# Mask and identity operands of the score matmuls moved from bf16 to float32r, with warm-up operands placed in the constants buffer

A Trainium2 kernel in raw Bass, reviewed for correctness before it was run.

## The reference

~~~python
import jax, jax.numpy as jnp
from jax import lax
import numpy as np
D_MODEL = 1024
BATCH = 1
SEQ = 256
DEPTH = 2
N_A_LAYERS = DEPTH // 2
N_B_LAYERS = DEPTH - N_A_LAYERS
NSA_HEADS = 16
NSA_HEAD_DIM = D_MODEL // NSA_HEADS
NSA_KV_GROUPS = 2
NSA_HEADS_PER_GROUP = NSA_HEADS // NSA_KV_GROUPS
NSA_KV_WIDTH = NSA_KV_GROUPS * NSA_HEAD_DIM
NSA_GATE_WIDTH = 3 * NSA_HEADS
NSA_IN_WIDTH = D_MODEL + 6 * NSA_KV_WIDTH + NSA_GATE_WIDTH
CMP_BLOCK = 32
CMP_STRIDE = 16
CMP_MLP_HIDDEN = 128
SLC_BLOCK = 64
SLC_TOPK = 16
WINDOW = 512
NSA_Q_BLOCK = 64
FORCE_BONUS = 1000.0
DIFF_HEADS = 8
DIFF_HEAD_DIM = D_MODEL // (2 * DIFF_HEADS)
DIFF_V_DIM = 2 * DIFF_HEAD_DIM
DIFF_Q_BLOCK = 128
ROPE_THETA = 500000.0
ROPE_FRACTION = 4
D_FF = 2816
DEEPNORM_ALPHA = (2 * DEPTH) ** 0.25
DEEPNORM_BETA = (8 * DEPTH) ** -0.25
NORM_EPS = 1e-5
NEG = -1e30
kernel_name = 'yoco_nsa_diffattn_macaron_deepnorm'
def partial_rope(x, positions):
    d = x.shape[-1]
    r = d // ROPE_FRACTION
    half = r // 2
    inv = ROPE_THETA ** (-jnp.arange(half, dtype=jnp.float32) * 2.0 / r)
    ang = positions.astype(jnp.float32)[:, None] * inv[None, :]
    cos = jnp.cos(ang)[:, None, :].astype(x.dtype)
    sin = jnp.sin(ang)[:, None, :].astype(x.dtype)
    x1 = x[..., :half]
    x2 = x[..., half:r]
    return jnp.concatenate([x1 * cos - x2 * sin, x1 * sin + x2 * cos, x[..., r:]], axis=-1)
def layer_norm(x, g, b):
    xf = x.astype(jnp.float32)
    mu = jnp.mean(xf, axis=-1, keepdims=True)
    var = jnp.mean(jnp.square(xf - mu), axis=-1, keepdims=True)
    return ((xf - mu) * lax.rsqrt(var + NORM_EPS) * g + b).astype(x.dtype)
def rms_norm(x, g):
    xf = x.astype(jnp.float32)
    return (xf * lax.rsqrt(jnp.mean(jnp.square(xf), axis=-1, keepdims=True) + NORM_EPS) * g).astype(x.dtype)
def post_norm(x, f, g, b):
    return layer_norm(DEEPNORM_ALPHA * x + f, g, b)
def swiglu(x, w_gate, w_up, w_down):
    return (jax.nn.silu(x @ w_gate) * (x @ w_up)) @ w_down
def compress(k, pos_emb, w1, b1, w2):
    B, S, G, Dh = k.shape
    n_c = (S - CMP_BLOCK) // CMP_STRIDE + 1
    idx = np.arange(n_c)[:, None] * CMP_STRIDE + np.arange(CMP_BLOCK)[None, :]
    blocks = k[:, idx] + pos_emb[:, None, :]
    blocks = jnp.swapaxes(blocks, 2, 3).reshape(B, n_c, G, CMP_BLOCK * Dh)
    return jax.nn.gelu(blocks @ w1 + b1) @ w2
def cmp_to_slc_matrix(n_c, n_sel):
    c0 = np.arange(n_c)[:, None] * CMP_STRIDE
    s0 = np.arange(n_sel)[None, :] * SLC_BLOCK
    ov = np.minimum(c0 + CMP_BLOCK, s0 + SLC_BLOCK) - np.maximum(c0, s0)
    return (np.clip(ov, 0, None) / CMP_BLOCK).astype(np.float32)
def nsa_mixer(x, w_in, pos_k, w1_k, b1_k, w2_k, pos_v, w1_v, b1_v, w2_v, w_out, positions):
    B, S, _ = x.shape
    H, G, Hg, Dh = NSA_HEADS, NSA_KV_GROUPS, NSA_HEADS_PER_GROUP, NSA_HEAD_DIM
    QB = NSA_Q_BLOCK
    proj = x @ w_in
    cuts = [int(c) for c in np.cumsum([D_MODEL] + [NSA_KV_WIDTH] * 6)]
    q, kc, vc, ks, vs, kw, vw, gates = jnp.split(proj, cuts, axis=-1)
    q = q.reshape(B, S, H, Dh) * (Dh ** -0.5)
    q_rot = partial_rope(q, positions)
    kv = lambda t: t.reshape(B, S, G, Dh)
    k_cmp = compress(kv(kc), pos_k, w1_k, b1_k, w2_k)
    v_cmp = compress(kv(vc), pos_v, w1_v, b1_v, w2_v)
    n_c = k_cmp.shape[1]
    n_sel = S // SLC_BLOCK
    k_blocks = partial_rope(kv(ks), positions).reshape(B, n_sel, SLC_BLOCK, G, Dh).transpose(0, 3, 1, 2, 4)
    v_blocks = kv(vs).reshape(B, n_sel, SLC_BLOCK, G, Dh).transpose(0, 3, 1, 2, 4)
    pad = ((0, 0), (WINDOW, 0), (0, 0), (0, 0))
    kw_pad = jnp.pad(partial_rope(kv(kw), positions), pad)
    vw_pad = jnp.pad(kv(vw), pad)
    cmp_end = jnp.asarray(np.arange(n_c) * CMP_STRIDE + CMP_BLOCK - 1)
    overlap = jnp.asarray(cmp_to_slc_matrix(n_c, n_sel))
    k_top = min(SLC_TOPK, n_sel)
    nqb = S // QB
    bi = jnp.arange(B)[:, None, None, None]
    gi = jnp.arange(G)[None, None, :, None]
    blk = jnp.arange(n_sel)
    def to_blocks(t):
        return jnp.moveaxis(t.reshape(B, nqb, QB, G, Hg, Dh), 1, 0)
    def step(args):
        qc, qr, i = args
        t = i * QB + jnp.arange(QB)
        vis = cmp_end[None, :] <= t[:, None]
        s = jnp.einsum('bqghd,bcgd->bqghc', qc, k_cmp).astype(jnp.float32)
        s = jnp.where(vis[None, :, None, None, :], s, NEG)
        p_cmp = jax.nn.softmax(s, axis=-1) * jnp.any(vis, axis=-1)[None, :, None, None, None]
        o_cmp = jnp.einsum('bqghc,bcgd->bqghd', p_cmp.astype(v_cmp.dtype), v_cmp)
        cur = t // SLC_BLOCK
        imp = jnp.einsum('bqghc,cn->bqgn', p_cmp, overlap)
        forced = (blk[None] == 0) | (blk[None] == cur[:, None]) | (blk[None] == cur[:, None] - 1)
        valid = blk[None] <= cur[:, None]
        imp = jnp.where(valid[None, :, None, :], imp + jnp.where(forced, FORCE_BONUS, 0.0)[None, :, None, :], NEG)
        _, sel = lax.top_k(imp, k_top)
        k_sel = k_blocks[bi, gi, sel]
        v_sel = v_blocks[bi, gi, sel]
        key_pos = sel[..., None] * SLC_BLOCK + jnp.arange(SLC_BLOCK)
        ok = key_pos <= t[None, :, None, None, None]
        s = jnp.einsum('bqghd,bqgnkd->bqghnk', qr, k_sel).astype(jnp.float32)
        s = jnp.where(ok[:, :, :, None], s, NEG)
        p = jax.nn.softmax(s.reshape(s.shape[:4] + (-1,)), axis=-1).reshape(s.shape)
        o_slc = jnp.einsum('bqghnk,bqgnkd->bqghd', p.astype(v_sel.dtype), v_sel)
        start = i * QB
        k_win = lax.dynamic_slice_in_dim(kw_pad, start, QB + WINDOW, axis=1)
        v_win = lax.dynamic_slice_in_dim(vw_pad, start, QB + WINDOW, axis=1)
        kpos = start - WINDOW + jnp.arange(QB + WINDOW)
        okw = (kpos[None] <= t[:, None]) & (kpos[None] > t[:, None] - WINDOW) & (kpos[None] >= 0)
        s = jnp.einsum('bqghd,bkgd->bqghk', qr, k_win).astype(jnp.float32)
        s = jnp.where(okw[None, :, None, None, :], s, NEG)
        p = jax.nn.softmax(s, axis=-1)
        o_win = jnp.einsum('bqghk,bkgd->bqghd', p.astype(v_win.dtype), v_win)
        return o_cmp, o_slc, o_win
    outs = lax.map(step, (to_blocks(q), to_blocks(q_rot), jnp.arange(nqb)))
    o_cmp, o_slc, o_win = [jnp.moveaxis(o, 0, 1).reshape(B, S, H, Dh) for o in outs]
    g = jax.nn.sigmoid(gates.reshape(B, S, 3, H))[..., None]
    o = g[:, :, 0] * o_cmp + g[:, :, 1] * o_slc + g[:, :, 2] * o_win
    return o.reshape(B, S, D_MODEL) @ w_out
def shared_kv(x, w_kv, positions):
    B, S, _ = x.shape
    k, v = jnp.split(x @ w_kv, [D_MODEL], axis=-1)
    k = k.reshape(B, S, 2, DIFF_HEADS, DIFF_HEAD_DIM)
    k1 = partial_rope(k[:, :, 0], positions)
    k2 = partial_rope(k[:, :, 1], positions)
    return k1, k2, v.reshape(B, S, DIFF_HEADS, DIFF_V_DIM)
def diff_mixer(x, k1, k2, v, w_q, lq1, lk1, lq2, lk2, subln_g, w_out, positions, lambda_init):
    B, S, _ = x.shape
    H, Dh, QB = DIFF_HEADS, DIFF_HEAD_DIM, DIFF_Q_BLOCK
    q = (x @ w_q).reshape(B, S, 2, H, Dh) * (Dh ** -0.5)
    q1 = partial_rope(q[:, :, 0], positions)
    q2 = partial_rope(q[:, :, 1], positions)
    lam = (jnp.exp(jnp.sum(lq1.astype(jnp.float32) * lk1.astype(jnp.float32)))
           - jnp.exp(jnp.sum(lq2.astype(jnp.float32) * lk2.astype(jnp.float32))) + lambda_init)
    nqb = S // QB
    to_blocks = lambda t: jnp.moveaxis(t.reshape(B, nqb, QB, H, Dh), 1, 0)
    kpos = jnp.arange(S)
    def step(args):
        q1b, q2b, i = args
        t = i * QB + jnp.arange(QB)
        mask = (kpos[None, :] <= t[:, None])[None, None]
        def attn_map(qb, k):
            s = jnp.einsum('bqhd,bkhd->bhqk', qb, k).astype(jnp.float32)
            return jax.nn.softmax(jnp.where(mask, s, NEG), axis=-1)
        a = attn_map(q1b, k1) - lam * attn_map(q2b, k2)
        return jnp.einsum('bhqk,bkhe->bqhe', a.astype(v.dtype), v)
    o = lax.map(step, (to_blocks(q1), to_blocks(q2), jnp.arange(nqb)))
    o = jnp.moveaxis(o, 0, 1).reshape(B, S, H, DIFF_V_DIM)
    o = rms_norm(o, subln_g) * (1.0 - lambda_init)
    return o.reshape(B, S, D_MODEL) @ w_out
def setup_inputs(seed: int = 0) -> dict:
    key = jax.random.key(seed)
    ks = jax.random.split(key, 32)
    f32 = jnp.float32
    nrm = lambda k, shape, scale: jax.random.normal(k, shape, f32) * scale
    D, F, Dh = D_MODEL, D_FF, NSA_HEAD_DIM
    L_flat = CMP_BLOCK * Dh
    return {
        'x': nrm(ks[0], (BATCH, SEQ, D), 1.0),
        'ffn1_w_gate': nrm(ks[1], (DEPTH, D, F), D ** -0.5),
        'ffn1_w_up': nrm(ks[2], (DEPTH, D, F), D ** -0.5),
        'ffn1_w_down': nrm(ks[3], (DEPTH, F, D), F ** -0.5 * DEEPNORM_BETA),
        'ffn2_w_gate': nrm(ks[4], (DEPTH, D, F), D ** -0.5),
        'ffn2_w_up': nrm(ks[5], (DEPTH, D, F), D ** -0.5),
        'ffn2_w_down': nrm(ks[6], (DEPTH, F, D), F ** -0.5 * DEEPNORM_BETA),
        'ln_g': 1.0 + nrm(ks[7], (DEPTH, 3, D), 0.02),
        'ln_b': nrm(ks[8], (DEPTH, 3, D), 0.02),
        'a_w_in': nrm(ks[9], (N_A_LAYERS, D, NSA_IN_WIDTH), D ** -0.5),
        'a_cmp_pos_k': nrm(ks[10], (N_A_LAYERS, CMP_BLOCK, Dh), 0.02),
        'a_cmp_w1_k': nrm(ks[11], (N_A_LAYERS, L_flat, CMP_MLP_HIDDEN), L_flat ** -0.5),
        'a_cmp_b1_k': nrm(ks[12], (N_A_LAYERS, CMP_MLP_HIDDEN), 0.02),
        'a_cmp_w2_k': nrm(ks[13], (N_A_LAYERS, CMP_MLP_HIDDEN, Dh), CMP_MLP_HIDDEN ** -0.5),
        'a_cmp_pos_v': nrm(ks[14], (N_A_LAYERS, CMP_BLOCK, Dh), 0.02),
        'a_cmp_w1_v': nrm(ks[15], (N_A_LAYERS, L_flat, CMP_MLP_HIDDEN), L_flat ** -0.5),
        'a_cmp_b1_v': nrm(ks[16], (N_A_LAYERS, CMP_MLP_HIDDEN), 0.02),
        'a_cmp_w2_v': nrm(ks[17], (N_A_LAYERS, CMP_MLP_HIDDEN, Dh), CMP_MLP_HIDDEN ** -0.5),
        'a_w_out': nrm(ks[18], (N_A_LAYERS, D, D), D ** -0.5 * DEEPNORM_BETA),
        'b_w_kv_shared': nrm(ks[19], (D, 2 * D), D ** -0.5),
        'b_w_q': nrm(ks[20], (N_B_LAYERS, D, D), D ** -0.5),
        'b_lambda_q1': nrm(ks[21], (N_B_LAYERS, DIFF_HEAD_DIM), 0.1),
        'b_lambda_k1': nrm(ks[22], (N_B_LAYERS, DIFF_HEAD_DIM), 0.1),
        'b_lambda_q2': nrm(ks[23], (N_B_LAYERS, DIFF_HEAD_DIM), 0.1),
        'b_lambda_k2': nrm(ks[24], (N_B_LAYERS, DIFF_HEAD_DIM), 0.1),
        'b_subln_g': 1.0 + nrm(ks[25], (N_B_LAYERS, DIFF_V_DIM), 0.02),
        'b_w_out': nrm(ks[26], (N_B_LAYERS, D, D), D ** -0.5 * DEEPNORM_BETA),
    }
def reference(x, ffn1_w_gate, ffn1_w_up, ffn1_w_down, ffn2_w_gate, ffn2_w_up, ffn2_w_down,
              ln_g, ln_b, a_w_in, a_cmp_pos_k, a_cmp_w1_k, a_cmp_b1_k, a_cmp_w2_k,
              a_cmp_pos_v, a_cmp_w1_v, a_cmp_b1_v, a_cmp_w2_v, a_w_out,
              b_w_kv_shared, b_w_q, b_lambda_q1, b_lambda_k1, b_lambda_q2, b_lambda_k2,
              b_subln_g, b_w_out):
    S = x.shape[1]
    positions = jnp.arange(S)
    k1 = k2 = v = None
    for layer in range(DEPTH):
        x = post_norm(x, 0.5 * swiglu(x, ffn1_w_gate[layer], ffn1_w_up[layer], ffn1_w_down[layer]),
                      ln_g[layer, 0], ln_b[layer, 0])
        if layer < N_A_LAYERS:
            mix = nsa_mixer(x, a_w_in[layer], a_cmp_pos_k[layer], a_cmp_w1_k[layer], a_cmp_b1_k[layer],
                            a_cmp_w2_k[layer], a_cmp_pos_v[layer], a_cmp_w1_v[layer], a_cmp_b1_v[layer],
                            a_cmp_w2_v[layer], a_w_out[layer], positions)
        else:
            j = layer - N_A_LAYERS
            lambda_init = 0.8 - 0.6 * float(np.exp(-0.3 * layer))
            mix = diff_mixer(x, k1, k2, v, b_w_q[j], b_lambda_q1[j], b_lambda_k1[j], b_lambda_q2[j],
                             b_lambda_k2[j], b_subln_g[j], b_w_out[j], positions, lambda_init)
        x = post_norm(x, mix, ln_g[layer, 1], ln_b[layer, 1])
        x = post_norm(x, 0.5 * swiglu(x, ffn2_w_gate[layer], ffn2_w_up[layer], ffn2_w_down[layer]),
                      ln_g[layer, 2], ln_b[layer, 2])
        if layer == N_A_LAYERS - 1:
            k1, k2, v = shared_kv(x, b_w_kv_shared, positions)
    return x
_drawn_inputs = setup_inputs
def setup_inputs(seed=0):
    import zlib
    import numpy as np
    out = dict(_drawn_inputs(seed))
    spreads = {}
    factors = {'a_cmp_pos_k': 23.298,
     'a_cmp_w1_k': 2.775,
     'a_cmp_b1_k': 64.0,
     'a_cmp_w2_k': 2.895,
     'a_cmp_pos_v': 8.0,
     'a_cmp_b1_v': 8.0,
     'b_lambda_q1': 8.0,
     'b_lambda_k1': 8.0,
     'b_subln_g': 27.523}
    for name, (base, spread) in spreads.items():
        noise = np.random.default_rng([zlib.crc32(name.encode()), seed]).standard_normal(out[name].shape)
        drawn = base * np.exp(spread * noise) if base else spread * noise
        out[name] = __import__('jax').numpy.asarray(drawn.astype(out[name].dtype))
    for name, factor in factors.items():
        out[name] = (out[name] * factor).astype(out[name].dtype)
    return out
~~~

## The kernel before

This version passed the check below.

Parts that the change does not touch are left out, as marked.

~~~python
from contextlib import ExitStack
import concourse.bass as bass
from concourse import mybir
F32 = mybir.dt.float32
F32R = mybir.dt.float32r
BF16 = mybir.dt.bfloat16
ALU = mybir.AluOpType
ACT = mybir.ActivationFunctionType
AX = mybir.AxisListType
P = 128
SEQ, D, FF, DEPTH = 256, 1024, 2816, 2
TOKS = SEQ // P
KT = D // P
FT = FF // P
NSA_HEADS, NSA_GROUPS, DH = 16, 2, 64
CMP_BLOCK, CMP_STRIDE, HID = 32, 16, 128
N_CMP = (SEQ - CMP_BLOCK) // CMP_STRIDE + 1
SLC_BLOCK, SLC_TOPK, WINDOW = 64, 16, 512
DIFF_HEADS, DIFF_V = 8, 128
ROT = DH // 4
KV_COLS = 6 * NSA_GROUPS * DH + 3 * NSA_HEADS
ALPHA = (2 * DEPTH) ** 0.25
EPS = 1e-5
NEG = -1e30
LAMBDA_INIT = 0.8 - 0.6 * 0.7408182206817179
assert SEQ // SLC_BLOCK <= SLC_TOPK and SEQ <= WINDOW
assert TOKS == 2 and KT == 8
C_COS, C_SIN, C_CMP, C_ANY, C_HEAD, C_COLS = 0, 32, 64, 96, 98, 106
KC, VC, KS, VS, KW, VW, GT = 0, 128, 256, 384, 512, 640, 768
SLOTS = 4
UNIT = 2048
G_FULL = FF // 512
HALF = FF - 512 * G_FULL
UNITS_GU = 4 * G_FULL + 2
UNITS_DOWN = FT // 2
UNITS_FFN = UNITS_GU + UNITS_DOWN
DOWN_GROUPS = [[0, 1, 2], [3, 4, 5, 6], [7, 8, 9, 10]]
assert HALF == 256 and DOWN_GROUPS[-1][-1] == UNITS_DOWN - 1
STAGES = ["ffn0", "nsa_in", "nsa_out", "ffn1", "kv", "ffn2", "diff_q", "diff_out", "ffn3"]
STAGE_UNITS = {"nsa_in": 8, "nsa_out": 4, "kv": 8, "diff_q": 4, "diff_out": 4}
STAGE_UNITS.update({f"ffn{i}": UNITS_FFN for i in range(4)})
NORM_OF = {"ffn0": 0, "nsa_out": 1, "ffn1": 2, "ffn2": 3, "diff_out": 4, "ffn3": 5}
# ... lines 43 to 52 left out
NSA_JOBS, NSA_TURNS = attention_jobs(NSA_HEADS // 2)
DIFF_JOBS, DIFF_TURNS = attention_jobs(DIFF_HEADS // 2)
TILE0_DONE = {"nsa": (14, 15), "diff": (7, 9)}
DIFF_NORM_STEP = {0: 6, 1: 8, 2: 12}
OUT_LOW_STEPS = {8: (0,), 9: (1, 2), 10: (3,), 11: (4, 5), 12: (6,), 13: (7,)}
DIFF_OUT_STEPS = {9: (0,), 10: (1,), 11: (2,), 12: (3,), 13: (4,)}
PCT_STEPS = (3, 7)
COMPRESSED_SHARE_STEPS = (2, 13)
SECOND_COMPRESSED = {2: range(0, 3), 3: range(3, 6), 4: range(6, 8)}
LATE_PARTS = {"nsa": {6: (0,), 9: (1,), 11: (2,), 13: (3,)}}
DIFF_EARLY = [("kr", tok, part) for tok in range(TOKS) for part in range(4)] + [("qr", 0, 0), ("qr", 0, 1)]
DIFF_LATE = {0: ((("qr", 0, 2),), (("qr", 0, 3),)), 2: ((("qr", 1, 0),), (("qr", 1, 1),)),
             6: ((("qr", 1, 2),), (("qr", 1, 3),))}
DIFF_QUERY_STEPS = {0: (4, 5), 1: (6,), 2: (7,)}
# ... lines 67 to 130 left out
UNIT_OF, FILL_OF, TURN_OF, SPLIT_OF = count_events()
# ... lines 132 to 138 left out
N_UNITS = UNIT_OF["ffn3"] + UNITS_FFN
SUMS_FFN = 2 * (G_FULL - 1) + 1
# ... lines 141 to 148 left out
        return 4, KV_COLS - 512
    return 4, 512
def build_program(nc, x_in, x_turned, const, squares_in, w_gate_up, w_downs, ln_g, ln_b, w_in, w_out_a,
                  cmp_pos, cmp_w1, cmp_b1, cmp_w2, w_kv, w_q, lambdas, subln_g, w_out_b, out):
    with ExitStack() as ctx:
        def sb(name, shape, dt=F32, scope=ctx):
            return scope.enter_context(nc.sbuf_tensor(name, shape, dt))
        def sem(name):
            return ctx.enter_context(nc.semaphore(name))
        raw = sb("raw", [P, SLOTS, UNIT])
        w_hi = sb("w_hi", [P, SLOTS, UNIT], F32R)
        w_lo = sb("w_lo", [P, SLOTS, UNIT], F32R)
        x = sb("x", [P, TOKS, D])
        y = sb("y", [P, TOKS, D])
        xt = sb("xt", [P, 2, KT, SEQ], F32R)
        xt_hi, xt_lo = xt[:, 0], xt[:, 1]
        norm_gb = sb("norm_gb", [P, 2, D])
        probs = norm_gb[:].rearrange("p a c -> p (a c)")[:, 0:1536].rearrange("p (j c) -> p j c", j=3)
        w1k = norm_gb[:].rearrange("p a (b h) -> p (a b) h", h=HID)
        cst = sb("cst", [P, C_COLS])
        id_r = sb("id_r", [P, P + DH], F32R)
        id_bf = sb("id_bf", [P, P], BF16)
        diag_bf = sb("diag_bf", [P, P], BF16)
        pos_sb = sb("pos_sb", [P, 2, CMP_BLOCK // 2])
        b1_sb = sb("b1_sb", [P, 2])
        w2_sb = sb("w2_sb", [P, 2, DH])
        w2k2 = sb("w2k2", [P, 2, DH])
        lam_in = sb("lam_in", [P, 4, DH])
        lam = sb("lam", [P, 4])
        sub_g = sb("sub_g", [P, 1])
        half_pow = sb("half_pow", [P, 4])
        stats = sb("stats", [P, 3, 6])
        mean_var = sb("mean_var", [P, TOKS, 2])
        total = sb("total", [P, TOKS, 4])
        rstd = sb("rstd", [P, TOKS, 2])
        rope_a = sb("rope_a", [P, 16, ROT])
        rope_b = sb("rope_b", [P, 16, ROT])
        neg_max = sb("neg_max", [P, 3, 4])
        sums = sb("sums", [P, TOKS, 2, NSA_HEADS])
        share = sb("share", [P, 2, NSA_HEADS])
        rms = sb("rms", [P, 3, 4, 4])
        late = ExitStack()
        with late:
            k_nat = sb("k_nat", [P, TOKS, D], scope=late)
# ... lines 193 to 218 left out
        lam_pr = y[:, 0, 0:2 * DH].rearrange("p (a d) -> p a d", d=DH)
        squares = y[:, 1, 0:2 * P]
        sil = y[:, :, 0:512]
        h_nat = y[:, :, 512:1024]
# ... lines 223 to 238 left out
        acc = ctx.enter_context(nc.psum_tensor("acc", [P, 4, 512], F32))
        trb = ctx.enter_context(nc.psum_tensor("trb", [P, 2, 512], F32))
        aux = ctx.enter_context(nc.psum_tensor("aux", [P, 2, 512], F32))
        half_gate, half_up = [aux[:]], [acc[:, 0:2]]
        full_gate, full_up = [trb[:], acc[:, 0:2]], [aux[:], acc[:, 2:4]]
        score_bank = [acc[:, 0], acc[:, 1], aux[:, 0]]
        diff_bank = [(acc[:, 0], acc[:, 1], aux[:, 0], aux[:, 1])[i % 4 if i < 8 else 2 + i % 2] for i in range(12)]
        const_in = sem("const_in")
        squares_landed = sem("squares_landed")
# ... lines 248 to 254 left out
        turned_hi = sem("turned_hi")
        warm_ready = sem("warm_ready")
        out_hi = sem("out_hi")
        half_query_full = sem("half_query_full")
# ... lines 259 to 266 left out
        half_ready = sem("half_ready")
        acc_free = sem("acc_free")
        silu_done = sem("silu_done")
        gate_summed = sem("gate_summed")
# ... lines 271 to 276 left out
        tr_hi = sem("tr_hi")
        tr_free = [sem(f"tr_free{bank}") for bank in range(2)]
        beside_hi = sem("beside_hi")
        beside_ready = sem("beside_ready")
# ... lines 281 to 285 left out
        rstd_ready = sem("rstd_ready")
        masks_ready = sem("masks_ready")
        rope_done = sem("rope_done")
        hid_full = sem("hid_full")
# ... lines 290 to 295 left out
        cexp_done = sem("cexp_done")
        gate_exp = sem("gate_exp")
        score_full = sem("score_full")
        max_ready = sem("max_ready")
        exp_done = sem("exp_done")
        turn_full = sem("turn_full")
        cmp_out = sem("cmp_out")
        turn_read = sem("turn_read")
        cmp_read = sem("cmp_read")
        turn_mixed = sem("turn_mixed")
        lam_sum = sem("lam_sum")
        lam_exp = sem("lam_exp")
        dve_step = sem("dve_step")
        pool_step = sem("pool_step")
        maps_joined = sem("maps_joined")
        rms_ready = sem("rms_ready")
        squares_summed = sem("squares_summed")
        rms_pow = sem("rms_pow")
        out_done = sem("out_done")
        ident = id_r[:, 0:P].bitcast(F32)
        swap = id_r[:, DH:DH + P]
        cos2 = cst[:, C_COS:C_COS + 32].rearrange("p (t r) -> p t r", t=TOKS)
        sin2 = cst[:, C_SIN:C_SIN + 32].rearrange("p (t r) -> p t r", t=TOKS)
        cmp_mask = cst[:, C_CMP:C_CMP + 32].rearrange("p (t c) -> p t c", t=TOKS)
        def weights(buf, n):
            k, c = unit_shape(n)
            return buf[:, n % SLOTS, 0:k * c].rearrange("p (k c) -> p k c", k=k)
        def rows(w, r0, k, c0, c):
            return w[r0:r0 + k * P, c0:c0 + c].rearrange("(k p) c -> p k c", p=P)
        def bc(ap, *shape):
            return ap.broadcast_to(list(shape))
        def filled(eng, stage, g, tok):
            if tok == 0:
                eng.wait_ge(tile0_full, TILE0_FILLS[stage, g])
            else:
                eng.wait_ge(unit_used, units_through(stage, g))
        block = ctx.enter_context(nc.Block())
        @block.sync
        def _(sp):
            def load_x(tok):
                sp.dma_start(x[:, tok, :], x_in[tok * P:(tok + 1) * P, :]).then_inc(x_landed[tok], 16)
            def load(n, src, freed=None):
                if freed is not None:
# ... lines 339 to 342 left out
            def load_ffn(stage):
# ... lines 344 to 354 left out
                def first_group():
# ... lines 356 to 360 left out
                    for j in range(4):
# ... lines 362 to 365 left out
                        if j == 1:
                            sp.dma_start(squares, squares_in).then_inc(squares_landed, 16)
                if stage == "ffn0":
                    first_group()
                else:
                    group(0, True)
                for half in range(2):
                    load(n0 + 4 + half, rows(w_gate_up[i], half * 512, 4, 2 * full, 512))
                with sp.Fori(1, G_FULL) as g:
                    group(g, False)
                if stage == "ffn0":
                    for tok in range(TOKS):
# ... lines 378 to 406 left out
        def _(pool):
# ... lines 408 to 412 left out
            pool.wait_ge(unit_used, 8)
            pool.dma_start(cst[:], const).then_inc(const_in, 16)
            for dst, src in ((pos_sb[:], cmp_pos.rearrange("b p l -> p b l")), (b1_sb[:], cmp_b1),
                             (w2_sb[:], cmp_w2.rearrange("b h d -> h b d")),
# ... lines 417 to 467 left out
            for tok in range(TOKS):
                pool.wait_ge(acc_free, FILL_OF["nsa_in", 0, tok] + 1)
                link(rotate(heads_of(kv_a, tok, KS, 2), tok, 2))
                ins = rotate(heads_of(kv_a, tok, KW, 2), tok, 2)
                ins.then_inc(rope_done, 1)
                pool.wait_ge(rope_done, tok + 1)
            for tok in range(TOKS):
                pool.wait_ge(acc_free, FILL_OF["nsa_in", 1, tok] + 1)
                pool.wait_ge(tr_full, TURN_OF["q", tok, 1] + 1)
                if tok:
# ... lines 478 to 484 left out
            for tok in range(TOKS):
                pool.wait_ge(acc_free, FILL_OF["kv", 0, tok] + 1)
                if tok:
                    pool.wait_ge(rope_done, 5)
# ... lines 489 to 501 left out
            def rotate_queries(tok, half):
                if half == 0:
                    pool.wait_ge(half_query_out, tok + 1)
                else:
                    pool.wait_ge(acc_free, FILL_OF["diff_q", 0, tok] + 1)
                pool.wait_ge(rope_done, 6 + 2 * tok + half)
                rotate(heads_of(dq, tok, half * 512, 8), tok, 8).then_inc(rope_done, 1)
# ... lines 509 to 536 left out
        def _(act):
# ... lines 538 to 576 left out
            def ffn_stage(stage, pending):
# ... lines 578 to 590 left out
                if stage == "ffn0":
                    act.wait_ge(unit_used, n0 + 2)
                    act.wait_ge(masks_ready, 2)
                    silu(0)
                    silu(1)
# ... lines 596 to 680 left out
            def duplicate(tok):
                act.wait_ge(acc_free, FILL_OF["nsa_in", 0, tok] + 1)
                for j, c in enumerate((KC, VC)):
                    src = kv_a[:, tok, c:c + 2 * DH].rearrange("p (g d) -> p g d", d=DH).unsqueeze(2)
# ... lines 685 to 701 left out
            for j in range(2):
                copy_turned(("ks", j), nks[:, 1, j].rearrange("p g (t c) -> p (g t) c", c=P))
            act.wait_ge(acc_free, FILL_OF["nsa_in", 0, 1] + 1)
            for tok in range(TOKS):
                ins = act.activation(gate[:, tok, :], kv_a[:, tok, GT:GT + 48], ACT.Exp, scale=-1.0)
# ... lines 707 to 785 left out
        def _(dve):
# ... lines 787 to 826 left out
            def norm(stage, tok, meanwhile=None):
# ... lines 828 to 833 left out
                dve.scalar_tensor_tensor(y[:, tok, :], x[:, tok, :], ALPHA,
                                         acc[:, 2 * tok:2 * tok + 2].rearrange("p a c -> p (a c)"),
                                         ALU.mult, ALU.add, accum_out=total[:, tok, 0:1]).then_inc(acc_free, 1)
                dve.wait_ge(acc_free, e + 1)
                link(dve.tensor_scalar(total[:, tok, 1:2], total[:, tok, 0:1], 1.0 / D, None, ALU.mult))
                dve.tensor_scalar(total[:, tok, 2:3], total[:, tok, 1:2], -1.0, None, ALU.mult).then_inc(mean_ready, 1)
# ... lines 840 to 847 left out
            def ffn_stage(stage, pending):
                n0, i0, s0 = UNIT_OF[stage], TOKS * int(stage[3]), SUMS_FFN * int(stage[3])
                pending()
                def gated(tok):
                    dve.wait_ge(silu_done, i0 + tok + 1)
                    dve.scalar_tensor_tensor(h_nat[:, tok], sil[:, tok], 0.5, acc[:, 2 * tok + 1], ALU.mult,
                                             ALU.mult).then_inc(acc_free, 1)
                def summed(to, pairs, done):
                    for part, banks in enumerate(pairs):
# ... lines 857 to 920 left out
            def last_norm():
# ... lines 922 to 930 left out
                filled(dve, "ffn3", "down", tok)
                ins = dve.tensor_tensor(y[:, tok, 768:1024], y[:, tok, 768:1024], aux[:, 0, 0:256], ALU.add)
                link(ins)
                ins = dve.bn_stats(stats[:, 2, :], y[:, tok, 768:1024])
# ... lines 935 to 946 left out
            def out_stage(stage):
                n = UNIT_OF[stage] + 4
                norm(stage, 0)
                split_units(n, n + 1)
                x_low(stage, 0)
                split_units(n + 1, n + 3)
                norm(stage, 1, lambda: split_units(n + 3, n + 4))
            def maxima(jobs, i, base, bank):
                _, tok, heads, _ = jobs[i]
                maps = 2 * len(heads)
                dve.wait_ge(score_full, base + i + 1)
                dve.tensor_reduce(neg_max[:, i % 3, 0:maps], bank.rearrange("p (m k) -> p m k", m=maps), AX.X, ALU.max,
                                  negate=True).then_inc(max_ready, 1)
            def split_piece(j, k):
                part = slice(k * 512, (k + 1) * 512)
                dve.wait_ge(piece_hi, 4 * j + k + 1)
                dve.tensor_tensor(w_lo[:, j, part], raw[:, j, part], w_hi[:, j, part].bitcast(F32),
                                  ALU.subtract).then_inc(piece_lo, 1)
            def turned_low(part):
                kts = slice(2 * part, 2 * part + 2)
                dve.wait_ge(turned_hi, part + 1)
                dve.tensor_tensor(xt_lo[:, kts], x_raw[:, kts], xt_hi[:, kts].bitcast(F32), ALU.subtract)
            dve.memset(diag_bf[:], 1.0).then_inc(warm_ready, 1)
            for j in range(4):
                for k in range(4):
                    if j < 2 and k % 2 == 0:
                        turned_low(2 * j + k // 2)
                    split_piece(j, k)
                dve.wait_ge(piece_lo, 4 * (j + 1))
                dve.sem_inc(lo_ready, 1)
                if j == 2:
                    dve.wait_ge(squares_landed, 16)
                    dve.wait_ge(unit_used, 1)
                    dve.tensor_copy(id_r[:, 0:P], squares[:, 0:P])
                    dve.tensor_copy(id_r[:, P:P + DH], squares[:, 0:DH]).then_inc(masks_ready, 1)
                    dve.tensor_copy(id_bf[:], squares[:, 0:P]).then_inc(acc_free, 1)
                    dve.tensor_copy(diag_bf[:], squares[:, P:2 * P]).then_inc(masks_ready, 1)
            ffn_stage("ffn0", lambda: None)
            n0 = UNIT_OF["nsa_in"]
            x_low("ffn0", 1)
            dve.wait_ge(small_in, 80)
            dve.wait_ge(const_in, 16)
            dve.tensor_copy(w2k2[:, 0, :], w2_sb[:, 0, :])
            dve.tensor_copy(w2k2[:, 1, :], w2_sb[:, 0, :])
            dve.memset(hid_rep[:], 0.0)
            link(dve.memset(kcb[:], 0.0))
            for tok in range(TOKS):
                filled(dve, "nsa_in", 0, tok)
                dve.tensor_copy(kv_a[:, tok, :], acc[:, 2 * tok:2 * tok + 2].rearrange("p a c -> p (a c)")[
                    :, 0:KV_COLS]).then_inc(acc_free, 1)
                split_units(n0 + 4 + 2 * tok, n0 + 6 + 2 * tok)
            for b in range(2):
                if b:
                    for k in range(2):
                        split_beside(k)
                t = TURN_OF["kc", b]
                dve.wait_ge(tr_full, t + 1)
                for g in range(NSA_GROUPS):
                    for r in range(2):
                        rr = slice(r * DH, (r + 1) * DH)
                        lanes = trb[rr, t % 2, g * SEQ:(g + 1) * SEQ].rearrange("p (c l r) -> p c l r", l=8, r=2)
                        for a in range(2):
                            ins = dve.tensor_tensor(
                                blk[rr, b, 8 * a:8 * a + 8, g * N_CMP:(g + 1) * N_CMP],
                                lanes[:, a:a + N_CMP, :, r].rearrange("p c l -> p l c"),
                                bc(pos_sb[rr, b, 8 * a:8 * a + 8].unsqueeze(2), DH, 8, N_CMP), ALU.add)
                ins.then_inc(tr_free[t % 2], 1)
            def queries_out(tok):
                filled(dve, "nsa_in", 1, tok)
                dve.tensor_scalar(nq[:, tok, :], acc[:, 2 * tok:2 * tok + 2].rearrange("p a c -> p (a c)"),
                                  DH ** -0.5, None, ALU.mult).then_inc(acc_free, 1)
            def copy_queries(tok):
                for part in range(2):
# ... lines 1020 to 1028 left out
            for r in range(2):
                rr = slice(r * DH, (r + 1) * DH)
                ins = dve.tensor_copy(kcb[rr, :, r, 0:N_CMP],
                                      aux[rr, 0, 64:64 + 2 * N_CMP].rearrange("p (g c) -> p g c", g=2))
            ins.then_inc(cmp_ready, 1)
            dve.wait_ge(cmp_full, 2)
            heads8 = cst[:, C_HEAD:C_HEAD + 8].unsqueeze(2)
            for g in range(NSA_GROUPS):
                ins = dve.tensor_tensor(vcb[:, g], bc(aux[:, 1, 64 + g * DH:64 + (g + 1) * DH].unsqueeze(1), P, 8, DH),
                                        bc(heads8, P, 8, DH), ALU.mult)
            ins.then_inc(cmp_ready, 1)
# ... lines 1040 to 1045 left out
            def compressed_shift(tok):
                dve.wait_ge(cs_full, tok + 1)
                dve.tensor_tensor(cs[:, tok], aux[:, tok, 0:256].rearrange("p (h c) -> p h c", c=16),
                                  bc(cmp_mask[:, tok:tok + 1, :], P, NSA_HEADS, 16), ALU.add).then_inc(cs_copied, 1)
                dve.wait_ge(cs_copied, tok + 1)
                link(dve.tensor_reduce(cmax[:, tok, :], cs[:, tok], AX.X, ALU.max))
                dve.tensor_tensor(cs[:, tok], cs[:, tok], bc(cmax[:, tok, :].unsqueeze(2), P, NSA_HEADS, 16),
                                  ALU.subtract).then_inc(cs_shifted, 1)
            def copy_compressed(tok):
# ... lines 1055 to 1135 left out
            def diff_queries_out(tok, half):
# ... lines 1137 to 1143 left out
                dve.tensor_scalar(dq[:, tok, half * 512:(half + 1) * 512], acc[:, 2 * tok + half], DH ** -0.5, None,
                                  ALU.mult).then_inc(acc_free if half else half_query_out, 1)
            split_beside(4)
            diff_queries_out(0, 0)
# ... lines 1148 to 1196 left out
            def diff_norm(turn):
# ... lines 1198 to 1200 left out
                dve.tensor_tensor(to.rearrange("p (k d) -> p k d", d=DIFF_V), o.rearrange("p (k d) -> p k d", d=DIFF_V),
                                  bc(rms[:, 2, turn, :].unsqueeze(2), P, 4, DIFF_V), ALU.mult).then_inc(turn_mixed, 1)
            for i, sc, tr, pv in job_steps(DIFF_JOBS):
                if sc:
# ... lines 1205 to 1228 left out
        def _(pe):
# ... lines 1230 to 1255 left out
            def run_units(tok, n0, js, emit, ready=None, between=None, inner=None):
# ... lines 1257 to 1265 left out
                return ins
            def turn_blocks(t, bank, blocks, wait):
                if wait is not None:
                    pe.wait_ge(tr_free[bank], wait)
                for j, b in enumerate(blocks):
                    ins = pe.transpose(trb[:, bank, j * P:(j + 1) * P], b, ident)
# ... lines 1272 to 1284 left out
            def open_acc(e):
                if e >= 2:
                    pe.wait_ge(acc_free, e - 1)
            def finish(tok, ins):
                if tok == 0:
# ... lines 1290 to 1311 left out
            def first_groups(n0, e0):
                for j in range(4):
                    if j == 3:
                        pe.wait_ge(masks_ready, 2)
                    hi, lo = weights(w_hi, n0 + j), weights(w_lo, n0 + j)
                    for k, toks in ([(k, range(TOKS)) for k in range(4)] if j < 3 else
# ... lines 1318 to 1331 left out
            def ffn_stage(stage, turn_rest, operand, next_x):
                n0, e0, s0 = UNIT_OF[stage], FILL_OF[stage, "first", 0], SUMS_FFN * int(stage[3])
                def turn_h(tok):
                    pe.wait_ge(acc_free, e0 + tok + 1)
                    turn(("h", stage, tok), [h_nat[:, tok, j * P:(j + 1) * P] for j in range(4)])
                if stage == "ffn0":
                    first_groups(n0, e0)
                    pe.wait_ge(acc_free, e0 + 1)
                else:
                    group(0, e0, n0, range(4), columns_unit, None, (*operand, 0), {3: {1: turn_rest}})
# ... lines 1342 to 1344 left out
                for half in range(2):
# ... lines 1346 to 1349 left out
                    pe.wait_ge(lo_ready, n0 + 4 + half + 1)
                    wide_unit(n0 + 4 + half, half, [aux[:, 0], aux[:, 1], acc[:, 0], acc[:, 1]])
                for tok in range(TOKS):
                    copied("h", stage, tok)
                with pe.Fori(1, G_FULL) as g:
                    for j in range(4):
# ... lines 1356 to 1362 left out
                        def second_banks():
                            pe.wait_ge(up_summed, s0 + 1)
                        wide_unit(n, j % 2, [bank[:, b] for bank in (full_gate, full_up)[j // 2] for b in range(2)],
                                  second_banks if j == 0 else None)
                emit = rows_unit(ht_hi, ht_lo, FT)
# ... lines 1368 to 1391 left out
            def last_quarters(n, j):
                hi, lo = weights(w_hi, n), weights(w_lo, n)
                for quarter, bank in enumerate((acc[:, 3, 0:256], aux[:, 0, 0:256])):
                    cols = slice(512 + quarter * 256, 768 + quarter * 256)
                    if quarter:
                        pe.wait_ge(stats_ready, 2 * NORM_OF["ffn3"] + 1)
                    for k in range(2):
                        kt = 2 * j + k
                        ins = three(bank, ht_hi[:, kt, P:2 * P], ht_lo[:, kt, P:2 * P], hi[:, k, cols], lo[:, k, cols],
                                    quarter == 1 and k == 0, k == 1)
                    if quarter == 0:
                        ins.then_inc(half_full, 1)
                return ins
            def nsa_out_stage():
                n0, e = UNIT_OF["nsa_out"], FILL_OF["nsa_out", 0, 0]
                emit = rows_unit(xt_hi, xt_lo, KT)
                def turn_o():
                    pe.wait_ge(turn_mixed, len(NSA_TURNS))
                    turn_wide(("x", "nsa_o", 1), nq[:, 1, :])
                pe.wait_ge(exp_done, len(NSA_JOBS))
                group(0, e, n0, range(4), emit, {3: turn_o}, ("x", "nsa_o", 0))
                group(1, e + 1, n0, range(4), emit, {2: lambda: turn_x("nsa_out", 0)}, ("x", "nsa_o", 1))
            def masks(maps):
                return diag_bf[:].unsqueeze(1).broadcast_to([P, maps, P])
            def scores(jobs, i, bank, q_t, key_t):
                _, tok, heads, _ = jobs[i]
                width = P * (tok + 1)
                maps = [(h, m) for h in heads for m in range(2)]
                if tok == 0:
                    pe.matmul(bank.rearrange("p (m c) -> p m c", c=P), id_bf[:], masks(4), start=True, stop=False)
                for k, (h, m) in enumerate(maps):
                    for part in range(2):
                        ins = pe.matmul(bank[:, k * width:(k + 1) * width], q_t(h, m)[:, tok * P:(tok + 1) * P],
                                        key_t(h, m, part)[:, 0:width], start=(tok == 1 and k == 0 and part == 0),
                                        stop=(tok == 0 and part == 1 and k == len(maps) - 1))
                if tok == 1:
                    ins = pe.matmul(bank.rearrange("p (m c) -> p m c", m=2)[:, :, P:2 * P], id_bf[:], masks(2),
                                    start=False, stop=True)
                ins.then_inc(score_full, 1)
            def turn_p(kind, i, base):
                pe.wait_ge(exp_done, base + i + 1)
                turn(("p", kind, i), [probs[:, i % 3, j * P:(j + 1) * P] for j in range(4)])
            def values(kind, jobs, j, v_of, width, first, per_turn):
                turn_no, tok, heads, last = jobs[j]
                if j == 3 or ends_turn_at(jobs, j - 1):
                    first(turn_no)
                copied("p", kind, j)
                k = 0
                for h in heads:
                    for m in range(2):
                        for kb in range(tok + 1):
                            ins = pe.matmul(acc[:, 2 + m, (h % per_turn) * width:(h % per_turn + 1) * width],
                                            turned_probs[:, j % 2, k * P:(k + 1) * P], v_of(h, m, kb), start=(kb == 0),
                                            stop=(kb == tok))
                            k += 1
                if last:
                    ins.then_inc(turn_full, 1)
            def warm_up(n):
                for _ in range(n):
                    pe.matmul(aux[:, 0, 0:P], diag_bf[:], diag_bf[:], start=True, stop=True)
            pe.wait_ge(warm_ready, 1)
            warm_up(40)
            ffn_stage("ffn0", lambda: None, ("x", "start"), True)
            n0 = UNIT_OF["nsa_in"]
            def turn_kc(b):
                pe.wait_ge(k_dup, 2)
                turn(("kc", b), [y[:, tok, b * 256 + g * P:b * 256 + (g + 1) * P] for g in range(NSA_GROUPS)
                                 for tok in range(TOKS)])
            def turn_kr(m):
                pe.wait_ge(beside_ready, 2)
                turn(("kr", m), [beside[tok][:, 2 * m + g].rearrange("p s d -> p (s d)").bitcast(F32)
                                 for g in range(NSA_GROUPS) for tok in range(TOKS)])
            def swap_halves(name, of, src):
                t = TURN_OF[name]
                copied(*of)
                pe.wait_ge(tr_free[t % 2], t // 2)
                pe.matmul(trb[:, t % 2], swap, src, start=True, stop=True).then_inc(tr_full, 1)
            def hidden(b, k, of):
                if k == 0:
                    copied("kc", b)
                    pe.wait_ge(w1_in, 32)
                w = w1k if b == 0 else w1v[:]
                pairs = CMP_BLOCK // 2
                for pair in range(k * pairs // of, (k + 1) * pairs // of):
                    ins = pe.matmul(aux[:, b, 0:2 * N_CMP], w[:, pair, :], blk[:, b, pair, :], start=(pair == 0),
                                    stop=(pair == pairs - 1))
                if k == of - 1:
                    ins.then_inc(hid_full, 1)
            def second_layer():
                pe.wait_ge(hid_ready, 1)
                pe.matmul(aux[:, 0, 64:64 + 2 * N_CMP], w2k2[:].rearrange("p r d -> p (r d)"), hid[:, 0, :],
                          start=True, stop=True).then_inc(cmp_full, 1)
                pe.wait_ge(cmp_ready, 1)
                for g in range(NSA_GROUPS):
                    ins = pe.matmul(aux[:, 1, 64 + g * DH:64 + (g + 1) * DH],
                                    hid_rep[:, g].rearrange("p h c -> p (h c)"), w2_sb[:, 1, :], start=True, stop=True)
                ins.then_inc(cmp_full, 1)
            def turn_q(tok):
                pe.wait_ge(acc_free, FILL_OF["nsa_in", 1, tok] + 1)
                turn_wide(("q", tok), nq[:, tok, :])
            def turn_heads(name, tok, part, k):
# ... lines 1493 to 1495 left out
            def compressed_scores(tok, pairs=range(NSA_HEADS // 2)):
# ... lines 1497 to 1501 left out
                for pair in pairs:
                    ins = pe.matmul(aux[:, tok, pair * 32:(pair + 1) * 32], nqt[:, pair, tok * P:(tok + 1) * P],
                                    kcb[:, pair // 4].rearrange("p r c -> p (r c)"), start=True, stop=True)
                if pairs[-1] == NSA_HEADS // 2 - 1:
                    ins.then_inc(cs_full, 1)
# ... lines 1507 to 1520 left out
            def nsa_first(turn_no):
# ... lines 1522 to 1525 left out
                    pe.wait_ge(cs_copied, 2)
                if g == 0:
                    copied("pc", tok)
                pe.matmul(aux[:, 1], pct[:, 2 * tok + g, :], vcb[:, g].rearrange("p h d -> p (h d)"), start=True,
                          stop=True).then_inc(cmp_out, 1)
                if turn_no:
                    pe.wait_ge(turn_read, turn_no)
            pe.wait_ge(masks_ready, 2)
            pe.wait_ge(acc_free, e + 3)
            def nsa_scores(i):
                if i < 8 and i % 2 == 0:
                    copied("qr", "nsa", 0, i // 2)
                if 8 <= i < 24 and i % 4 == 0:
                    copied("qr", "nsa", 1, i // 4 - 2)
                if i >= 3:
                    pe.wait_ge(exp_done, i - 2)
                both_maps(i)
            def both_maps(i):
                _, tok, heads, _ = NSA_JOBS[i]
                bank = score_bank[i % 3]
                if tok == 0:
                    pe.matmul(bank.rearrange("p (m c) -> p m c", c=P), id_bf[:], masks(4), start=True, stop=False)
                for k, h in enumerate(heads):
                    both = bank[:, 2 * k * P:2 * (k + 1) * P] if tok == 0 else bank
                    both = both.rearrange("p (m c) -> p m c", m=2)
                    for part in range(2):
                        ins = pe.matmul(both, nqs[:, h, tok * P:(tok + 1) * P],
                                        nks[:, part, :, h // 8, 0:P * (tok + 1)], start=(tok == 1 and part == 0),
                                        stop=(tok == 0 and part == 1 and h == heads[-1]))
                if tok == 1:
                    ins = pe.matmul(both[:, :, P:2 * P], id_bf[:], masks(2), start=False, stop=True)
                ins.then_inc(score_full, 1)
            for i, sc, tr, pv in job_steps(NSA_JOBS):
                if i == 0:
                    for m in range(2):
                        copied("ks", m)
                if i == 2:
                    pe.wait_ge(cs_copied, 1)
                if sc and not ends_turn_at(NSA_JOBS, pv - 2):
                    nsa_scores(i)
                if i == 0:
                    turn_q(1)
                if i in SECOND_COMPRESSED:
                    compressed_scores(1, SECOND_COMPRESSED[i])
                if tr:
                    turn_p("nsa", i - 2, 0)
                if i in PCT_STEPS:
                    tok = PCT_STEPS.index(i)
                    pe.wait_ge(cexp_done, tok + 1)
                    turn(("pc", tok), [cs[:, tok, 8 * g:8 * g + 8].rearrange("p h c -> p (h c)") for g in range(NSA_GROUPS)])
                for part in LATE_PARTS["nsa"].get(i, ()):
                    turn_heads(("qr", "nsa"), 1, part, 3)
# ... lines 1578 to 1587 left out
            nsa_out_stage()
            ffn_stage("ffn1", lambda: turn_x("nsa_out", 1), ("x", "nsa_out"), True)
            n0, e = UNIT_OF["kv"], FILL_OF["kv", 0, 0]
            group(0, e, n0, range(4), columns_unit, None, ("x", "ffn1", 0), {3: {2: lambda: turn_x("ffn1", 1)}})
            group(1, e + 1, n0, range(4), columns_unit, None, ("x", "ffn1", 1))
            group(0, e + 2, n0 + 4, range(4), columns_unit)
            group(1, e + 3, n0 + 4, range(4), columns_unit)
            ffn_stage("ffn2", lambda: None, ("x", "ffn1"), True)
            n0, e = UNIT_OF["diff_q"], FILL_OF["diff_q", 0, 0]
            def diff_turn(name, tok, part):
# ... lines 1598 to 1627 left out
            def diff_values(j):
# ... lines 1629 to 1631 left out
                elif DIFF_JOBS[j - 1][3] and turn_no == 1:
                    pe.wait_ge(acc_free, e + 2)
                elif DIFF_JOBS[j - 1][3]:
                    pe.wait_ge(turn_mixed, len(NSA_TURNS) + turn_no - 1)
# ... lines 1636 to 1658 left out
            for i, sc, tr, pv in job_steps(DIFF_JOBS):
# ... lines 1660 to 1665 left out
                if i == 0:
                    pe.wait_ge(acc_free, e + 1)
                if sc:
                    if i >= 8:
# ... lines 1670 to 1701 left out
def constants():
# ... lines 1703 to 1709 left out
    for tok in range(TOKS):
        a = np.tile(ang[tok * P:(tok + 1) * P], (1, 2))
# ... lines 1712 to 1719 left out
def kernel(**inputs):
# ... lines 1721 to 1725 left out
    def dram(name, a):
        a = np.ascontiguousarray(a)
        arrays[name] = a
        return nc.dram_tensor(name, a.shape, mybir.dt.from_np(a.dtype), kind="ExternalInput").ap()
# ... lines 1730 to 1741 left out
    args = [
# ... lines 1743 to 1760 left out
        nc.dram_tensor("out", (SEQ, D), F32, kind="ExternalOutput").ap(),
# ... lines 1762 to 1766 left out
~~~

## The change

The causal mask is added to the attention scores by a matmul of an identity with a mask tile. The change feeds that matmul from the float32r identity that already exists for transposes and from a new float32r mask tile, so that the separate bf16 identity and its copy go away. The 40 warm-up matmuls no longer borrow the mask tile. They read ones from the first 64 columns of `cst`, viewed as bf16, before the constants are loaded there. The accumulator release that rode on the dropped copy becomes a plain semaphore increment.

~~~diff
--- before.py
+++ after.py
@@ -166,10 +166,9 @@
         probs = norm_gb[:].rearrange("p a c -> p (a c)")[:, 0:1536].rearrange("p (j c) -> p j c", j=3)
         w1k = norm_gb[:].rearrange("p a (b h) -> p (a b) h", h=HID)
         cst = sb("cst", [P, C_COLS])
         id_r = sb("id_r", [P, P + DH], F32R)
-        id_bf = sb("id_bf", [P, P], BF16)
-        diag_bf = sb("diag_bf", [P, P], BF16)
+        diag_r = sb("diag_r", [P, P], F32R)
         pos_sb = sb("pos_sb", [P, 2, CMP_BLOCK // 2])
         b1_sb = sb("b1_sb", [P, 2])
         w2_sb = sb("w2_sb", [P, 2, DH])
         w2k2 = sb("w2k2", [P, 2, DH])
@@ -313,8 +312,9 @@
         rms_pow = sem("rms_pow")
         out_done = sem("out_done")
         ident = id_r[:, 0:P].bitcast(F32)
         swap = id_r[:, DH:DH + P]
+        warm = cst[:, 0:P // 2].bitcast(BF16)
         cos2 = cst[:, C_COS:C_COS + 32].rearrange("p (t r) -> p t r", t=TOKS)
         sin2 = cst[:, C_SIN:C_SIN + 32].rearrange("p (t r) -> p t r", t=TOKS)
         cmp_mask = cst[:, C_CMP:C_CMP + 32].rearrange("p (t c) -> p t c", t=TOKS)
         def weights(buf, n):
@@ -965,9 +965,9 @@
             def turned_low(part):
                 kts = slice(2 * part, 2 * part + 2)
                 dve.wait_ge(turned_hi, part + 1)
                 dve.tensor_tensor(xt_lo[:, kts], x_raw[:, kts], xt_hi[:, kts].bitcast(F32), ALU.subtract)
-            dve.memset(diag_bf[:], 1.0).then_inc(warm_ready, 1)
+            dve.memset(warm, 1.0).then_inc(warm_ready, 1)
             for j in range(4):
                 for k in range(4):
                     if j < 2 and k % 2 == 0:
                         turned_low(2 * j + k // 2)
@@ -978,10 +978,10 @@
                     dve.wait_ge(squares_landed, 16)
                     dve.wait_ge(unit_used, 1)
                     dve.tensor_copy(id_r[:, 0:P], squares[:, 0:P])
                     dve.tensor_copy(id_r[:, P:P + DH], squares[:, 0:DH]).then_inc(masks_ready, 1)
-                    dve.tensor_copy(id_bf[:], squares[:, 0:P]).then_inc(acc_free, 1)
-                    dve.tensor_copy(diag_bf[:], squares[:, P:2 * P]).then_inc(masks_ready, 1)
+                    dve.tensor_copy(diag_r[:], squares[:, P:2 * P]).then_inc(masks_ready, 1)
+                    dve.sem_inc(acc_free, 1)
             ffn_stage("ffn0", lambda: None)
             n0 = UNIT_OF["nsa_in"]
             x_low("ffn0", 1)
             dve.wait_ge(small_in, 80)
@@ -1411,22 +1411,22 @@
                 pe.wait_ge(exp_done, len(NSA_JOBS))
                 group(0, e, n0, range(4), emit, {3: turn_o}, ("x", "nsa_o", 0))
                 group(1, e + 1, n0, range(4), emit, {2: lambda: turn_x("nsa_out", 0)}, ("x", "nsa_o", 1))
             def masks(maps):
-                return diag_bf[:].unsqueeze(1).broadcast_to([P, maps, P])
+                return diag_r[:].unsqueeze(1).broadcast_to([P, maps, P])
             def scores(jobs, i, bank, q_t, key_t):
                 _, tok, heads, _ = jobs[i]
                 width = P * (tok + 1)
                 maps = [(h, m) for h in heads for m in range(2)]
                 if tok == 0:
-                    pe.matmul(bank.rearrange("p (m c) -> p m c", c=P), id_bf[:], masks(4), start=True, stop=False)
+                    pe.matmul(bank.rearrange("p (m c) -> p m c", c=P), id_r[:, 0:P], masks(4), start=True, stop=False)
                 for k, (h, m) in enumerate(maps):
                     for part in range(2):
                         ins = pe.matmul(bank[:, k * width:(k + 1) * width], q_t(h, m)[:, tok * P:(tok + 1) * P],
                                         key_t(h, m, part)[:, 0:width], start=(tok == 1 and k == 0 and part == 0),
                                         stop=(tok == 0 and part == 1 and k == len(maps) - 1))
                 if tok == 1:
-                    ins = pe.matmul(bank.rearrange("p (m c) -> p m c", m=2)[:, :, P:2 * P], id_bf[:], masks(2),
+                    ins = pe.matmul(bank.rearrange("p (m c) -> p m c", m=2)[:, :, P:2 * P], id_r[:, 0:P], masks(2),
                                     start=False, stop=True)
                 ins.then_inc(score_full, 1)
             def turn_p(kind, i, base):
                 pe.wait_ge(exp_done, base + i + 1)
@@ -1447,9 +1447,9 @@
                 if last:
                     ins.then_inc(turn_full, 1)
             def warm_up(n):
                 for _ in range(n):
-                    pe.matmul(aux[:, 0, 0:P], diag_bf[:], diag_bf[:], start=True, stop=True)
+                    pe.matmul(aux[:, 0, 0:P], warm, warm, start=True, stop=True)
             pe.wait_ge(warm_ready, 1)
             warm_up(40)
             ffn_stage("ffn0", lambda: None, ("x", "start"), True)
             n0 = UNIT_OF["nsa_in"]
@@ -1543,18 +1543,18 @@
             def both_maps(i):
                 _, tok, heads, _ = NSA_JOBS[i]
                 bank = score_bank[i % 3]
                 if tok == 0:
-                    pe.matmul(bank.rearrange("p (m c) -> p m c", c=P), id_bf[:], masks(4), start=True, stop=False)
+                    pe.matmul(bank.rearrange("p (m c) -> p m c", c=P), id_r[:, 0:P], masks(4), start=True, stop=False)
                 for k, h in enumerate(heads):
                     both = bank[:, 2 * k * P:2 * (k + 1) * P] if tok == 0 else bank
                     both = both.rearrange("p (m c) -> p m c", m=2)
                     for part in range(2):
                         ins = pe.matmul(both, nqs[:, h, tok * P:(tok + 1) * P],
                                         nks[:, part, :, h // 8, 0:P * (tok + 1)], start=(tok == 1 and part == 0),
                                         stop=(tok == 0 and part == 1 and h == heads[-1]))
                 if tok == 1:
-                    ins = pe.matmul(both[:, :, P:2 * P], id_bf[:], masks(2), start=False, stop=True)
+                    ins = pe.matmul(both[:, :, P:2 * P], id_r[:, 0:P], masks(2), start=False, stop=True)
                 ins.then_inc(score_full, 1)
             for i, sc, tr, pv in job_steps(NSA_JOBS):
                 if i == 0:
                     for m in range(2):
~~~

## The check

The check is the build for the chip, then a run in the instruction-level simulator with its race detector on. The run must end, and the outputs must be finite and agree with the reference within bounds. The ways it can end:

A. it passes
B. a data race: two accesses to the same memory (SBUF, PSUM or DRAM) that nothing orders, a PSUM bank conflict among them
C. a semaphore race: a wait that different increments can meet, or an increment or clear that is not ordered with a wait and can change what the wait sees
D. deadlock or hang: instructions wait on each other for ever, whether the build finds the cycle, the simulator stops, or the run times out
E. NaN or inf turns up in an output or on the way
F. wrong values: finite, but they differ from the reference by more than the check allows
G. a read of memory that was never written or still holds another tile's data, or an access out of bounds
H. the build refuses the kernel: no space, an operand or instruction that the hardware rules do not allow, or a check of the builder such as low-precision accumulation
I. the chip stops the program with an error

## The review, before the run

**Reuse of `cst` by the warm-up (largest new hazard).** Three parties touch the first 256 bytes of each row.
- DVE writes them with `dve.memset(warm, 1.0).then_inc(warm_ready, 1)`.
- PE reads them in `warm_up(40)`, after `pe.wait_ge(warm_ready, 1)`.
- The Pool queue overwrites them with `pool.dma_start(cst[:], const)`.

The DMA stands behind `pool.wait_ge(unit_used, 8)`. PE raises `unit_used` as it finishes weight units, all of them after the warm-up in its program. The Trainium skill's TensorE page says matmuls start and complete in program order, so the chain memset, warm-up, unit 8, DMA is closed. The old code relied on the same argument with a tighter bound: it overwrote `diag_bf` after `unit_used` 1. Readers of `cos2`, `cmp_mask` and the head columns need the DMA anyway, and it covers all 106 columns, so no ones survive.

**The bf16 view.** `cst[:, 0:P // 2].bitcast(BF16)` is 64 fp32 columns, 256 bytes, so 128 bf16 columns. That matches the 128x128 output `aux[:, 0, 0:P]`. The other visible bitcasts keep the element size, so this one depends on the builder rescaling the last dimension. If it did not, the shapes would disagree at build.

**`acc_free`.** The old first increment rode on the `id_bf` copy; the new one is `dve.sem_inc(acc_free, 1)`. The count is unchanged, so every `FILL_OF` threshold keeps its meaning. `turn_h` waits for `e0 + tok + 1` and must mean `gated(tok)`, so the numbering already includes this initial increment. A sequencer increment may fire before the preceding copy finishes, but nobody needs `acc_free` as proof of that copy: the tiles are announced by `masks_ready`. The next visible increment on DVE is `gated(0)`, behind `silu_done`, which follows in program order. `dve.sem_inc(lo_ready, 1)` is a precedent for the call.

**`masks_ready` and `squares`.** It still reaches exactly 2: one on the second `id_r` copy and one on the `diag_r` copy, which is now the last reader of `squares`. `squares` lies in `y[:, 1, 0:256]`, which `sil` overwrites. ACT does `act.wait_ge(masks_ready, 2)` before `silu(0)`, so all three copies are done. PE waits for 2 at `j == 3` and again before attention, so both operands of the mask matmul are written. DVE's wait on `unit_used` 1 is now spare but closes no cycle, since PE reaches unit 0 without the masks.

**Operand rules.** `id_r` and `diag_r` are both float32r, each written by a `tensor_copy` with a float32r output, so the pair is uniform. The moving operand has at most 4 x 128 = 512 columns, one bank of output. The `swap` matmul already runs `id_r` as a float32r stationary operand into a full bank. The zero step sits on the middle dimension and the inner runs stay 128 long. The 3-D output patterns are unchanged.

**PSUM accumulation.** The `start` and `stop` flags are untouched. For tile 0 the mask matmul opens and writes the whole bank. For tile 1 the first score matmul opens it and the mask adds at the end. Only the operand dtype differs.

**Numerics.** Identity times mask gives the mask value plus zeros. float32r keeps the fp32 range, and a large negative mask needs no mantissa accuracy. Masked terms still vanish in the exponential.

**Space.** Two 256-byte tiles go and one 512-byte tile comes, so the total per partition is equal. The visible uses of the old names are all replaced.

**Least trusted place.** The size-changing `bitcast` together with float32r on a broadcast moving operand deserves the least trust. Both are builder questions. The reuse of `cst` comes next, and its ordering holds.

Chances: A 87%, B 4%, C 2%, D 1%, E 1%, F 1%, G 1%, H 3%, I 0%.

Forecast: A

## The result

The version passed the check. It also gave the right result on a Trainium2 chip.

## Why

**The borrowed columns of `cst`.** DVE writes ones with `dve.memset(warm, 1.0).then_inc(warm_ready, 1)`. PE reads them after `pe.wait_ge(warm_ready, 1)`. The constants arrive by `pool.dma_start(cst[:], const)`, behind `pool.wait_ge(unit_used, 8)`. In PE's program `warm_up(40)` stands before `ffn_stage("ffn0", ...)`, whose work lets `unit_used` reach 8. The Trainium skill's TensorE page says matmuls complete in program order, so the warm-up reads end before the DMA starts. The same chain orders the memset before the DMA, which refills all 106 columns. Without the wait on `unit_used`, nothing shown would order the DMA after the memset and the 40 reads (not run).

**The view.** 64 fp32 columns are 256 bytes, which is 128 bf16 columns. That fits `aux[:, 0, 0:P]` as output. The build accepted the view, so `bitcast` rescales the last dimension here. A slice of `0:P` would have asked for 128 fp32 or 256 bf16 columns, more than both the 106 columns of `cst` and the output width (not run).

**Counts.** The old `acc_free` increment rode on the `id_bf` copy, which is gone. `dve.sem_inc(acc_free, 1)` puts it back. Without it `acc_free` would run one behind at every later wait, and waits such as `pe.wait_ge(acc_free, e0 + tok + 1)` could stall (not run). `masks_ready` still gets two increments, one on the second `id_r` copy and one on the `diag_r` copy. `pe.wait_ge(masks_ready, 2)` and `act.wait_ge(masks_ready, 2)` are therefore still met.

**An increment not tied to a copy.** The skill's PSUM page says that a sequencer-only instruction can raise a semaphore before the engine work in front of it has finished. That does no harm here, because the visible users of the copied tiles wait on `masks_ready`, which rides on the copies themselves. Had the second `masks_ready` increment become the bare one, a wait for 2 would no longer have shown that the `diag_r` copy had finished (not run).

**The source of the copies.** `squares` is `y[:, 1, 0:2 * P]` and `sil` is `y[:, :, 0:512]`, so `silu` overwrites it. The last reader is now the `diag_r` copy, and it carries the second `masks_ready` increment. ACT waits for 2 before `silu(0)`. With the increment on an earlier copy, the last read would have been open to that overwrite (not run).

**Operands and numbers.** Identity and mask are both float32r, each filled by a `tensor_copy`. The moving operand has at most 4 × 128 = 512 columns, one bank. The `start` and `stop` flags are unchanged. Each output of the mask matmul is one mask value plus zeros. The outputs agreed with the reference in the simulator and came out right on the chip, so the new dtype keeps the masked terms out.

**Space.** Two bf16 tiles took 512 bytes per partition, and one float32r tile takes 512.

**Not settled.** The numbering in `FILL_OF` is left out, so what each `acc_free` threshold means cannot be counted line by line. The value that `squares_in` holds for masked entries is not shown. Whether the float32r matmuls change the run time is not shown either.

## On a chip

A simulator pass leaves open whether the bare `dve.sem_inc(acc_free, 1)` firing ahead of the copy in front of it would matter under real timing; that it can fire early rests on the skill's PSUM page, and that it should not matter rests on the `masks_ready` increments in the code. The result reported from a Trainium2 chip was right, but nothing shown says how many runs stand behind it.

## The review in hindsight

The review was right. The deciding step was the chain for `cst`: "the chain memset, warm-up, unit 8, DMA is closed". It placed the three parties in order through `warm_ready` and `unit_used`, and it used the in-order completion of matmuls for the only link that has no semaphore of its own.

The second useful step was to separate the two semaphores on the copies. It noted that the bare `acc_free` increment may fire early, and that "the tiles are announced by `masks_ready`".

Two steps leaned on the earlier pass more than on printed lines. "so the numbering already includes this initial increment" infers `FILL_OF` from what `turn_h` must mean; the unchanged count makes that enough. "a large negative mask" takes the mask's value as given, though the contents of `squares_in` are not printed.

## What to carry to other kernels

When a scratch operand is moved into a buffer that a later DMA fills, trace one chain from the scratch write through its last read to the wait in front of that DMA. When an instruction that carried a semaphore increment is deleted, restore the count. Check too whether any waiter relied on that increment as proof of finished data, because a sequencer-only increment with neither a wait for that data nor an explicit drain in front of it is no such proof. When a tile's source is shared scratch, check that the release stands behind every copy that reads it.
